# A change to a kernel

A Trainium2 kernel in raw Bass. Each change is traced through the code before it is run; then its result is given, and at the end why.

## The inputs

From the reference program:

~~~python
D_MODEL = 1024
BATCH = 1
SEQ = 2048
DEPTH = 1
CHUNK = 64
N_META = 16
LEAD_PAD = CHUNK - N_META
EPS = 1e-6
MIX_WIDTH = D_MODEL
M_HEADS = 4
M_WIDTH = MIX_WIDTH // 2
M_HEAD_DIM = M_WIDTH // M_HEADS
CONV_K = 4
G_HEADS = 4
G_WIDTH = MIX_WIDTH - M_WIDTH
G_V_DIM = G_WIDTH // G_HEADS
G_K_DIM = G_V_DIM // 2
G_K_WIDTH = G_HEADS * G_K_DIM
G_RANK = 16
G_TAU = 16.0
N_GROUPS = 4
EXPERTS_PER_GROUP = 8
N_EXPERTS = N_GROUPS * EXPERTS_PER_GROUP
TOP_K = 2
D_EXPERT = D_MODEL // 4
EXPERT_BLOCK = 128
IN_SPLITS = (2 * M_WIDTH, M_WIDTH, M_WIDTH, M_HEADS, M_HEADS, G_K_WIDTH, G_K_WIDTH, G_WIDTH, G_WIDTH, G_RANK)
IN_WIDTH = sum(IN_SPLITS)
F32 = jnp.float32
kernel_name = "hybrid_mlstm_gla_hiermoe"
_drawn_inputs = setup_inputs
def setup_inputs(seed: int = 0) -> dict:
    key = jax.random.key(seed)
    ks = jax.random.split(key, 24)
    nrm = lambda k, shape, scale: jax.random.normal(k, shape, F32) * scale
    gains = lambda k, shape: 1.0 + nrm(k, shape, 0.02)
    gate_b = jnp.stack([nrm(ks[6], (DEPTH, M_HEADS), 0.1),
                        jnp.linspace(3.0, 6.0, M_HEADS, dtype=F32) + nrm(ks[7], (DEPTH, M_HEADS), 0.1)], axis=1)
    return {
        "x": nrm(ks[0], (BATCH, SEQ, D_MODEL), 1.0),
        "meta_tokens": nrm(ks[1], (N_META, D_MODEL), 1.0),
        "norm1_g": gains(ks[2], (DEPTH, D_MODEL)),
        "w_in": nrm(ks[3], (DEPTH, D_MODEL, IN_WIDTH), D_MODEL ** -0.5),
        "conv_w": nrm(ks[4], (DEPTH, CONV_K, 2 * M_WIDTH), CONV_K ** -0.5),
        "conv_b": nrm(ks[5], (DEPTH, 2 * M_WIDTH), 0.02),
        "gate_b": gate_b,
        "m_norm_g": gains(ks[8], (DEPTH, M_WIDTH)),
        "a_w2": nrm(ks[9], (DEPTH, G_RANK, G_K_WIDTH), G_RANK ** -0.5),
        "a_b": nrm(ks[10], (DEPTH, G_K_WIDTH), 0.1),
        "g_norm_g": gains(ks[11], (DEPTH, G_WIDTH)),
        "w_out": nrm(ks[12], (DEPTH, MIX_WIDTH, D_MODEL), MIX_WIDTH ** -0.5),
        "norm2_g": gains(ks[13], (DEPTH, D_MODEL)),
        "wr_g": nrm(ks[14], (DEPTH, D_MODEL, N_GROUPS), D_MODEL ** -0.5),
        "br_g": nrm(ks[15], (DEPTH, N_GROUPS), 0.01),
        "wr_e": nrm(ks[16], (DEPTH, D_MODEL, N_EXPERTS), D_MODEL ** -0.5),
        "br_e": nrm(ks[17], (DEPTH, N_EXPERTS), 0.01),
        "w_gate": nrm(ks[18], (DEPTH, N_EXPERTS, D_MODEL, D_EXPERT), D_MODEL ** -0.5),
        "w_up": nrm(ks[19], (DEPTH, N_EXPERTS, D_MODEL, D_EXPERT), D_MODEL ** -0.5),
        "w_down": nrm(ks[20], (DEPTH, N_EXPERTS, D_EXPERT, D_MODEL), D_EXPERT ** -0.5),
        "final_norm_g": gains(ks[21], (D_MODEL,)),
    }
def setup_inputs(seed=0):
    import zlib
    import numpy as np
    out = dict(_drawn_inputs(seed))
    spreads = {}
    factors = {'conv_b': 4.298,
     'm_norm_g': 12.048,
     'g_norm_g': 9.703,
     'br_g': 64.0,
     'br_e': 19.248,
     'final_norm_g': 7.541,
     'norm2_g': 4.149}
    for name, (base, spread) in spreads.items():
        noise = np.random.default_rng([zlib.crc32(name.encode()), seed]).standard_normal(out[name].shape)
        drawn = base * np.exp(spread * noise) if base else spread * noise
        out[name] = __import__('jax').numpy.asarray(drawn.astype(out[name].dtype))
    for name, factor in factors.items():
        out[name] = (out[name] * factor).astype(out[name].dtype)
    return out
~~~

## The kernel

This version passes the check below. Parts that the changes do not touch are left out, as marked.

~~~python
import math
from contextlib import ExitStack
import concourse.bass as bass
from concourse import mybir
D_MODEL, SEQ, N_META = 1024, 2048, 16
EPS = 1e-6
M_HEADS, M_DIM, CONV_K = 4, 128, 4
G_HEADS, G_V, G_K, G_RANK, G_TAU = 4, 128, 64, 16, 16.0
M_WIDTH, G_WIDTH, G_KW = M_HEADS * M_DIM, G_HEADS * G_V, G_HEADS * G_K
N_GROUPS, PER_GROUP = 4, 8
N_EXPERTS = N_GROUPS * PER_GROUP
TOP_K, D_EXPERT = 2, 256
P = 128
KT = D_MODEL // P
CHUNKS = 1 + SEQ // P
# ... lines 16 to 30 left out
S_Q, S_K, S_QKG, S_V, S_O, S_VG, S_GG, S_MISC, S_CODE = [sum(hi - lo for lo, hi in W_SOURCES[:i])
                                                         for i in range(len(W_SOURCES))]
LN_QK = math.log(M_DIM ** -0.5 / 4)
LEVELS = [64, 32, 16, 8, 4, 2, 1]
# ... lines 35 to 60 left out
    if isinstance(index, int):
        return dram[index]
    return dram[bass.ds(index, 1)].rearrange("o p c -> (o p) c")
def place(nc, start, sizes):
    views, pos = {}, 0
    for name, size, dt in sizes:
        views[name] = nc.alloc_sbuf_tensor_at(name, [P, size], dt, offset=start + 4 * pos)[:, :]
        pos += size
    assert pos <= KT * IN_WIDTH
    return views
def router_views(nc, start):
    pairs = [(name + str(p), D_MODEL, dt) for name, dt in (("yT_", F32), ("h_", F32), ("y_hi", F32R), ("y_lo", F32R),
                                                           ("xn2_", F32)) for p in range(2)]
    views = place(nc, start, [("w_lo", KT * D_MODEL, F32R), ("w_hi", KT * D_MODEL, F32R)] + pairs +
# ... lines 75 to 80 stand in the diff
    ctx = ExitStack()
    with ctx:
        def sb(name, shape, dt=F32):
            return ctx.enter_context(nc.sbuf_tensor(name, shape, dt))
        def sem(name):
            return ctx.enter_context(nc.semaphore(name))
        w_in = c_all["region"][:, :].rearrange("p (k n) -> p k n", k=KT)
        a_w2 = sb("a_w2_sb", [G_RANK, G_KW])
        gate_bi = sb("gate_bi", [M_HEADS, 1])
        gate_bf = sb("gate_bf", [M_HEADS, 1])
        x_in = sb("x_in", [P, D_MODEL])
        xn = sb("xn", [P, D_MODEL])
        xss = sb("xss", [P, 1])
        xms = sb("xms", [P, 1])
# ... lines 95 to 111 left out
        cols = sb("cols", [P, 3 * M_HEADS])
# ... lines 113 to 128 left out
        xl = sb("xl", [P, len(LEVELS), 2, P])
        khat = sb("khat", [P, 2 * P])
        aT = sb("aT", [P, G_HEADS, P])
        s_st = sb("s_state", [P, 2, G_V])
        sq = qs[:, :, :].rearrange("p a b -> p (a b)")
        ss8 = sb("ss8", [P, M_HEADS + G_HEADS])
        ms8 = sb("ms8", [P, M_HEADS + G_HEADS])
        rs8 = sb("rs8", [P, M_HEADS + G_HEADS])
        cmask = sb("cmask", [P, P])
        lmask = sb("lmask", [P, len(LEVELS) + 1, P], U8)
        sel = sb("sel", [M_HEADS, M_HEADS, P])
        ones_gk = sb("ones_gk", [P, P])
        y = acc[:, :, :].rearrange("p a b -> p (a b)")
# ... lines 142 to 148 stand in the diff
        consts, masks, consts_v, x_zeroed = sem("consts"), sem("masks"), sem("consts_v"), sem("x_zeroed")
        x_loaded, x_ss, x_rs, xn_ready = sem("x_loaded"), sem("x_ss"), sem("x_rs"), sem("xn_ready")
        xT_ready, xnT_ready = sem("xT_ready"), sem("xnT_ready")
        q_ready, q_out, k_ready, k_out = sem("q_ready"), sem("q_out"), sem("k_ready"), sem("k_out")
        qkg_ready, qkg_out = sem("qkg_ready"), sem("qkg_out")
        v_ready, v_out, o_ready, o_out = sem("v_ready"), sem("v_out"), sem("o_ready"), sem("o_out")
        vg_ready, vg_out = sem("vg_ready"), sem("vg_out")
        gg_ready, gg_tanh, gate_done = sem("gg_ready"), sem("gg_tanh"), sem("gate_done")
        misc_ready, misc_out = sem("misc_ready"), sem("misc_out")
        gT_ready, gates_x, codeT_out = sem("gT_ready"), sem("gates_x"), sem("codeT_out")
        la_ready, gx_ready = sem("la_ready"), sem("gx_ready")
        ln_m, ln_g = sem("ln_m"), sem("ln_g")
        rows_ready, rows_exp = sem("rows_ready"), sem("rows_exp")
# ... lines 162 to 168 left out
        num_ready, h_ready, cu_ready, c_done = sem("num_ready"), sem("h_ready"), sem("cu_ready"), sem("c_done")
# ... lines 170 to 175 left out
        w_out_hi, w_out_lo = sem("w_out_hi"), sem("w_out_lo")
        c_all["mixer_sems"] = range(w_loaded[0].num, w_out_lo.num + 1)
        block = ctx.enter_context(nc.Block())
        N_LOOP = (CHUNKS - 3) // 2
        def chunk_program(eng, mix, before_last=None):
# ... lines 181 to 184 left out
            mix(CHUNKS - 2, (CHUNKS - 2) % 2)
            if before_last:
                before_last()
            mix(CHUNKS - 1, (CHUNKS - 1) % 2)
# ... lines 189 to 192 left out
        def is_last(c):
            return isinstance(c, int) and c == CHUNKS - 1
        @block.sync
        def _(sp):
# ... lines 197 to 209 left out
            for i, (lo, hi) in enumerate(W_SOURCES):
                sp.dma_start(w_in[:, :, pos:pos + hi - lo], w_rows[:, :, lo:hi]).then_inc(w_loaded[min(i, 7)], 16)
                pos += hi - lo
            sp.wait_ge(xn_ready, 1)
            sp.dma_start(x_in[:, :], at(t["x"], 0)).then_inc(x_loaded, 16)
            def mix(c, par):
                if not (isinstance(c, int) and c + 2 >= CHUNKS):
# ... lines 217 to 220 left out
            def before_last():
                sp.wait_ge(misc_ready, CHUNKS)
                w_out = t["w_out"].rearrange("(k p) n -> p k n", p=P)
                raw = views["w_raw"].rearrange("p (k n) -> p k n", k=KT)
                for g in range(2):
                    ks = slice(g * KT // 2, (g + 1) * KT // 2)
                    sp.dma_start(raw[:, ks, :], w_out[:, ks, :]).then_inc(w_out_loaded[g], 16)
                for p in range(2):
                    sp.dma_start(views[f"yT_{p}"], at(t["yT"], 1 + p)).then_inc(c_all["y_loaded"][p], 16)
                    sp.dma_start(views[f"h_{p}"], at(t["x"], p)).then_inc(c_all["x_loaded"][p], 16)
            chunk_program(sp, mix, before_last)
            sp.wait_ge(yT_stored, 16 * CHUNKS)
        @block.gpsimd
        def _(pool):
# ... lines 235 to 257 left out
            for i, half in enumerate(LEVELS):
                size = 2 * half
                m = lmask_f.rearrange("p (b h r) -> p b h r", h=2, r=half)
# ... lines 261 to 265 left out
                link(pool.affine_select(out=lmask_f.rearrange("p (b r) -> p b r", r=size),
                                        in_=lmask_f.rearrange("p (b r) -> p b r", r=size), compare_op=ALU.is_ge,
                                        fill=0.0, base=half - 1, pattern=[[size, P // size], [0, size]],
# ... lines 269 to 276 left out
            def mix(c, par):
                if not (isinstance(c, int) and c + 2 >= CHUNKS):
# ... lines 279 to 285 left out
            def before_last():
                for k in range(KT):
                    at_k = slice(k * D_MODEL, (k + 1) * D_MODEL)
                    pool.wait_ge(w_out_hi, k + 1)
                    pool.tensor_tensor(views["w_lo"][:, at_k], views["w_raw"][:, at_k],
                                       views["w_hi"][:, at_k].bitcast(F32), ALU.subtract).then_inc(w_out_lo, 1)
                pool.wait_ge(w_out_lo, KT)
            chunk_program(pool, mix, before_last)
        @block.scalar
        def _(act):
# ... lines 296 to 300 left out
            def x_norm(m):
# ... lines 302 to 308 left out
                nc.scalar.activation(xn[:, :], x_in[:, :], ACT.Copy, scale=xrs[:, :]).then_inc(xn_ready, 1)
            def out_q(m, par):
                act.wait_ge(q_ready, m + 1)
                nc.scalar.activation(conv_in[par][:, 0:4, CONV_K - 1:], bank[0][:, :].rearrange("p (a b) -> p a b", a=4),
                                     ACT.Copy).then_inc(q_out, 1)
            def out_k(m, par):
                act.wait_ge(k_ready, m + 1)
                nc.scalar.activation(conv_in[par][:, 4:8, CONV_K - 1:], bank[1][:, :].rearrange("p (a b) -> p a b", a=4),
                                     ACT.Copy).then_inc(k_out, 1)
            def out_qkg(m, par):
                act.wait_ge(qkg_ready, m + 1)
                b = bank[0][:, :].rearrange("p (a b) -> p a b", a=4)
                nc.scalar.activation(qg[par][:, :, :], b[:, 0:2, :], ACT.Copy, scale=G_K ** -0.5).then_inc(act_seq, 1)
                n[0] += 1
                nc.scalar.activation(kg[par][:, :, :], b[:, 2:4, :], ACT.Copy).then_inc(qkg_out, 1)
            def out_v(m, par):
                act.wait_ge(v_ready, m + 1)
                nc.scalar.activation(v_aug[par][:, :, 0:M_DIM], bank[1][:, :].rearrange("p (a b) -> p a b", a=4),
                                     ACT.Copy).then_inc(v_out, 1)
            def out_o(m, par):
                act.wait_ge(o_ready, m + 1)
                nc.scalar.activation(o_th[par][:, :], bank[0][:, :], ACT.Tanh, scale=0.5).then_inc(o_out, 1)
            def out_vg(m, par):
                act.wait_ge(vg_ready, m + 1)
                nc.scalar.activation(vg[par][:, :], bank[1][:, :], ACT.Copy).then_inc(vg_out, 1)
# ... lines 334 to 336 left out
            def out_misc(m, par):
                act.wait_ge(misc_ready, m + 1)
                nc.scalar.activation(misc[par][:, :], bank[4][:, 0:MISC], ACT.Copy).then_inc(misc_out, 1)
# ... lines 340 to 344 left out
            def mix(c, par):
                last, nxt = is_last(c), 1 - par
# ... lines 347 to 354 left out
                if not last:
                    link(nc.scalar.activation(conv_in[nxt][:, :, 0:CONV_K - 1], conv_in[par][:, :, P:], ACT.Copy))
# ... lines 357 to 373 left out
                if not last:
# ... lines 375 to 379 left out
                act.wait_ge(cols_ready, c + 1)
                for h in range(M_HEADS):
                    e = nc.scalar.activation(em[:, h, :], em[:, h, :], ACT.Exp, bias=cols[:, h:h + 1])
                    if h < M_HEADS - 1:
                        link(e)
                e.then_inc(em_exp, 1)
                act.wait_ge(kgt_ready, c + 1)
                nc.scalar.activation(khat[:, :], bank[5][:, 0:2 * P], ACT.Copy).then_inc(khat_out, 1)
                if last:
                    for k in range(KT):
                        if k % (KT // 2) == 0:
                            act.wait_ge(w_out_loaded[k // (KT // 2)], 16)
                        w_k = views["w_raw"][:, k * D_MODEL:(k + 1) * D_MODEL]
# ... lines 393 to 398 stand in the diff
                        x_norm(c + 2)
                    out_v(c + 1, nxt)
                act.wait_ge(h_ready, c + 1)
                nc.scalar.activation(sq, y[:, 0:M_WIDTH], ACT.Square).then_inc(sqm_ready, 1)
                if not last:
                    out_o(c + 1, nxt)
                act.wait_ge(og_ready, c + 1)
                for odd in range(2):
                    e = nc.scalar.activation(em[:, odd::2, :], bank[6 + odd][:, 0:2 * P].rearrange("p (a b) -> p a b", a=2),
                                             ACT.Square)
                    if odd == 0:
                        link(e)
                e.then_inc(sqg_ready, 1)
                if not last:
                    out_vg(c + 1, nxt)
                act.wait_ge(yT_ready, c + 1)
                for half in range(2):
                    e = nc.scalar.activation(yT[:, 4 * half:4 * half + 4, :],
                                             bank[2 + half][:, :].rearrange("p (a b) -> p a b", a=4), ACT.Copy)
                    if half == 0:
                        link(e)
                e.then_inc(yT_out, 1)
                if not last:
# ... lines 422 to 431 left out
        def _(pe):
            def channels(dst, col, tiles):
                for i in range(tiles):
                    for k in range(KT):
                        mm = nc.tensor.matmul(dst[:, i * P:(i + 1) * P], w_in[:, k, col + i * P:col + (i + 1) * P],
                                              xnT[:, k, :], start=(k == 0), stop=(k == KT - 1))
                return mm
            def tokens(dst, col, width):
                for k in range(KT):
                    mm = nc.tensor.matmul(dst, xnT[:, k, :], w_in[:, k, col:col + width],
# ... lines 442 to 452 left out
            def p_q(m):
                first(m, 0)
                pe.wait_ge(xnT_ready, m + 1)
                wait(pe, gate_done, m)
                channels(bank[0], S_Q, 4).then_inc(q_ready, 1)
            def p_k(m):
                first(m, 1)
                wait(pe, vg_out, m)
# ... lines 461 to 469 left out
            def p_o(m):
                first(m, 4)
                pe.wait_ge(qkg_out, m + 1)
                tokens(bank[0][:, :], S_O, M_WIDTH).then_inc(o_ready, 1)
# ... lines 474 to 496 left out
            def mix(c, par):
                last = is_last(c)
# ... lines 499 to 503 left out
                wait(pe, h_ready, c)
# ... lines 505 to 508 left out
                if not last:
# ... lines 510 to 527 left out
                if not last:
# ... lines 529 to 539 left out
                if not last:
# ... lines 541 to 545 left out
                for g, (levels, banks) in enumerate(LEVEL_GROUPS):
                    if g >= 2:
                        pe.wait_ge(lvl_done, g - 1)
                    for k, i in enumerate(levels):
                        for h in range(G_HEADS):
                            part = slice(G_K * (h % 2), G_K * (h % 2) + G_K)
                            if i < len(LEVELS):
                                k_side, q_side = xl[part, i, h // 2, :], second(xl[part, i, h // 2, :], i)
                                col = (2 * k + h // 2) * (P // 2)
                                dst = bank[banks[h % 2]][:, col:col + P // 2].rearrange("p (b r) -> p b r", r=LEVELS[i])
                            else:
                                k_side, q_side = kg[par][part, h // 2, :], qg[par][part, h // 2, :]
                                dst = bank[banks[h % 2]][:, (h // 2) * P:(h // 2 + 1) * P]
                            mm = nc.tensor.matmul(dst, k_side, q_side, start=True, stop=True)
                    mm.then_inc(lvl_ready, 1)
                    if g == 1 and not last:
# ... lines 562 to 565 left out
                for h in range(M_HEADS):
                    dst = bank[3 + 2 * (h // 2)][:, (h % 2) * 256:(h % 2) * 256 + M_DIM + 1]
                    nc.tensor.matmul(dst, pT[:, h, :], v_aug[par][:, h, :], start=True, stop=False)
                    mm = nc.tensor.matmul(dst, qs[:, h, :], c_st[:, h, :], start=False, stop=True)
                mm.then_inc(num_ready, 1)
                pe.wait_ge(kw_ready, c + 1)
                for h in range(M_HEADS):
                    dst = bank[4 - 2 * (h // 2)][:, (h % 2) * 256:(h % 2) * 256 + M_DIM + 1]
                    mm = nc.tensor.matmul(dst, kw[:, h, :], v_aug[par][:, h, :], start=True, stop=True)
                mm.then_inc(cu_ready, 1)
                if not last:
                    p_o(c + 1)
                pe.wait_ge(lvl_done, len(LEVEL_GROUPS))
                pe.sem_clear(lvl_done)
                wait(pe, s_done, c)
                for h in range(G_HEADS):
                    part = slice(G_K * (h % 2), G_K * (h % 2) + G_K)
                    dst = bank[6 + h % 2][:, (h // 2) * P:(h // 2 + 1) * P]
                    nc.tensor.matmul(dst, aT[:, h, :], vg[par][:, h * P:(h + 1) * P], start=True, stop=False)
                    mm = nc.tensor.matmul(dst, qi[part, h // 2, :], s_st[part, h // 2, :], start=False, stop=True)
                mm.then_inc(og_ready, 1)
                pe.wait_ge(h_ready, c + 1)
                for j in range(2):
                    mm = nc.tensor.matmul(bank[3][:, j * 2 * P:(j + 1) * 2 * P], khat[:, j * P:(j + 1) * P],
                                          vg[par][:, j * 2 * P:(j + 1) * 2 * P], start=True, stop=True)
# ... lines 591 to 596 stand in the diff
                for k in range(KT):
                    mm = nc.tensor.transpose(bank[2 + k // 4][:, (k % 4) * P:(k % 4 + 1) * P], y[:, k * P:(k + 1) * P],
                                             ident[:, :])
                mm.then_inc(yT_ready, 1)
                if not last:
                    p_gg(c + 1)
                    if not (isinstance(c, int) and c + 2 >= CHUNKS):
                        pe.wait_ge(yT_out, c + 1)
                        x_T(c + 2)
                    p_misc(c + 1)
            chunk_program(pe, mix)
        @block.vector
        def _(v):
            n = [0]
# ... lines 611 to 631 left out
            def out_xT(m):
                v.wait_ge(xT_ready, m + 1)
                wait(v, misc_ready, m)
                for half in range(2):
                    g = vec[:, R_NORM1 + 4 * half:R_NORM1 + 4 * half + 4]
                    e = nc.vector.tensor_tensor(xnT[:, 4 * half:4 * half + 4, :],
                                                bank[2 + half][:, :].rearrange("p (a b) -> p a b", a=4),
                                                g.unsqueeze(2).to_broadcast([P, 4, P]), ALU.mult)
                    if half == 0:
                        step(e)
                e.then_inc(xnT_ready, 1)
            def out_gate(m, par):
                v.wait_ge(gg_tanh, m + 1)
                nc.vector.scalar_tensor_tensor(gate2[par][:, :], gate2[par][:, :], 1.0, bank[0][:, :],
                                               ALU.add, ALU.mult).then_inc(gate_done, 1)
# ... lines 647 to 650 left out
            def mix(c, par):
                last, nxt = is_last(c), 1 - par
# ... lines 653 to 655 left out
                if not last:
# ... lines 657 to 690 left out
                link(nc.vector.scalar_tensor_tensor(rows["lf"][:, :], rows["fg"][:, :], 0.0, rows["l"][:, :],
                                                    ALU.min, ALU.subtract))
# ... lines 693 to 698 left out
                step(nc.vector.tensor_tensor(rows["a"][:, :], rows["ig2"][:, :], rows["b"][:, :], ALU.subtract))
                nc.vector.tensor_tensor(rows["c"][:, :], rows["b"][:, :], m_row[par][:, :],
                                        ALU.subtract).then_inc(rows_ready, 1)
                v.wait_ge(ln_g, c + 1)
                link(nc.vector.scalar_tensor_tensor(gx[:, :, :], gx[:, :, :], 0.0, gl[:, :, :], ALU.min, ALU.subtract))
# ... lines 704 to 710 left out
                for i, half in enumerate(LEVELS):
                    size = 2 * half
                    g = gb[:, :, :].rearrange("p j (b r) -> p j b r", r=size)
                    e = nc.vector.tensor_tensor(xl[:, i, :, :].rearrange("p j (b r) -> p j b r", r=size), g,
                                                g[:, :, :, half - 1:half].to_broadcast([P, 2, P // size, size]),
                                                ALU.subtract)
# ... lines 717 to 723 left out
                nc.vector.tensor_copy(cols[:, :], bank[5][:, 2 * P:2 * P + 3 * M_HEADS]).then_inc(cols_ready, 1)
# ... lines 725 to 732 left out
                nc.vector.tensor_tensor(kw[:, :, :], bank[2][:, :].rearrange("p (a b) -> p a b", a=4),
                                        cols[:, 2 * M_HEADS:].unsqueeze(2).to_broadcast([P, M_HEADS, P]),
                                        ALU.mult).then_inc(kw_ready, 1)
                v.wait_ge(ediff_ready, c + 1)
                for i, half in enumerate(LEVELS):
                    for side, src in ((0, kg), (1, qg)):
                        xv = xl[:, i, :, :].rearrange("p j (b h r) -> p j b h r", h=2, r=half)[:, :, :, side, :]
                        sv = src[par][:, :, :].rearrange("p j (b h r) -> p j b h r", h=2, r=half)[:, :, :, side, :]
# ... lines 741 to 748 left out
                for g, (levels, banks) in enumerate(LEVEL_GROUPS):
                    v.wait_ge(lvl_ready, g + 1)
                    for k, i in enumerate(levels):
                        settle()
                        for odd in range(2):
                            if i < len(LEVELS):
                                dst = second(aT[:, odd::2, :], i)
                                mask = second(lmask[:, i, :], i).unsqueeze(1).to_broadcast([P, 2, P // 2 // LEVELS[i], LEVELS[i]])
                                src = bank[banks[odd]][:, k * P:(k + 1) * P].rearrange("p (a b r) -> p a b r", a=2, r=LEVELS[i])
                            else:
                                dst = aT[:, odd::2, :]
                                mask = lmask[:, i, :].unsqueeze(1).to_broadcast([P, 2, P])
                                src = bank[banks[odd]][:, 0:2 * P].rearrange("p (a b) -> p a b", a=2)
                            e = nc.vector.copy_predicated(dst, mask, src)
                            if i == levels[-1] and odd == 1:
                                e.then_inc(lvl_done, 1)
                            else:
                                step(e)
# ... lines 767 to 772 stand in the diff
                    step(nc.vector.scalar_tensor_tensor(r4[:, 2 * b:2 * b + 2], den[b], -1.0,
                                                        cols[:, M_HEADS + 2 * b:M_HEADS + 2 * b + 2], ALU.mult, ALU.max))
                settle()
                for b in range(2):
                    step(nc.vector.tensor_tensor(r4[:, 2 * b:2 * b + 2], den[b], r4[:, 2 * b:2 * b + 2], ALU.max))
                settle()
                link(nc.vector.reciprocal(ri4[:, :], r4[:, :]))
                for b in range(2):
                    e = nc.vector.tensor_tensor(
                        y[:, b * 256:(b + 1) * 256].rearrange("p (a b) -> p a b", a=2),
                        bank[3 + 2 * b][:, :].rearrange("p (a b) -> p a b", a=2)[:, :, 0:M_DIM],
                        ri4[:, 2 * b:2 * b + 2].unsqueeze(2).to_broadcast([P, 2, M_DIM]), ALU.mult)
                    if b == 0:
                        step(e)
                e.then_inc(h_ready, 1)
# ... lines 788 to 802 left out
                for h in range(G_HEADS):
                    part, j = slice(G_K * (h % 2), G_K * (h % 2) + G_K), h // 2
# ... lines 805 to 810 left out
                v.wait_ge(h_ready, c + 1)
# ... lines 812 to 824 left out
                if not last:
# ... lines 826 to 833 left out
def router_phase(nc, t, c, h_all, logits):
    ctx = ExitStack()
    with ctx:
        def sb(name, shape, dt=F32):
            return ctx.enter_context(nc.sbuf_tensor(name, shape, dt))
        def sem(name):
            return ctx.enter_context(nc.semaphore(name))
        views = c["views"]
        yT, h, y_hi, y_lo = [[views[f"{n}{p}"] for p in range(2)] for n in ("yT_", "h_", "y_hi", "y_lo")]
        xn = [views[f"xn2_{p}"].rearrange("q (k p) -> q k p", k=KT) for p in range(2)]
        sq, zeros = views["squares"], views["zeros"]
        w_hi, w_lo = [views[n].rearrange("p (k n) -> p k n", k=KT) for n in ("w_hi", "w_lo")]
        wr = sb("wr", [P, KT, N_GROUPS + N_EXPERTS])
        br = sb("br", [P, N_GROUPS + N_EXPERTS])
        xT = sb("xn2T", [P, KT, P])
# ... lines 849 to 861 stand in the diff
        pool_seq = sem("pool_seq2")
        block = ctx.enter_context(nc.Block())
        def tiles(eng, body):
            with eng.Fori(0, TILES // 2 - 1) as j:
                for p in range(2):
                    body(j * 2 + p, j, p)
            for p in range(2):
                body(TILES - 2 + p, TILES // 2 - 1, p)
        def within(i, ahead):
            return not (isinstance(i, int) and i + ahead >= TILES)
        @block.sync
        def _(sp):
            sp.dma_start(g2[:, :], t["norm2_g"].partition_broadcast(P)).then_inc(g_loaded, 16)
            sp.dma_start(wr[:, :, 0:N_GROUPS], t["wr_g"].rearrange("(p k) n -> p k n", k=KT)).then_inc(r_loaded, 16)
            sp.dma_start(wr[:, :, N_GROUPS:], t["wr_e"].rearrange("(p k) n -> p k n", k=KT)).then_inc(r_loaded, 16)
            sp.dma_start(br[:, 0:N_GROUPS], t["br_g"].partition_broadcast(P)).then_inc(r_loaded, 16)
            sp.dma_start(br[:, N_GROUPS:], t["br_e"].partition_broadcast(P)).then_inc(r_loaded, 16)
            sp.wait_ge(zeroed, 1)
            def body(i, j, p):
                if within(i, 2):
                    sp.wait_ge(y_lo_out, i + 1)
                    sp.dma_start(yT[p], at(t["yT"], i + 3)).then_inc(y_loaded[p], 16)
                sp.wait_ge(xn_ready, i + 1)
                sp.dma_start(at(t["xn2"], i), xn[p].rearrange("q k p -> q (k p)")).then_inc(xn_free[p], 16)
                if within(i, 2):
                    sp.wait_ge(h_kept, i + 1)
# ... lines 888 to 929 left out
        @block.scalar
        def _(act):
            def high(i, j, p):
                act.wait_ge(y_loaded[p], (j + 1) * 16)
                wait(act, o_ready, i - 1)
                wait(act, y_lo_out, i - 1)
                nc.scalar.activation(y_hi[p], yT[p], ACT.Copy).then_inc(y_hi_out, 1)
            def square(i, j, p):
                act.wait_ge(h_ready, i + 1)
                wait(act, rs_ready, i)
                nc.scalar.activation(sq, h[p], ACT.Square, scale=D_MODEL ** -0.5, accum_out=ss[:, :]).then_inc(ss_ready, 1)
            def route(i, j, p):
                for half in range(2):
# ... lines 943 to 950 stand in the diff
                    high(i + 2, j + 1, p)
                route(i, j, p)
                if within(i, 1):
                    square(i + 1, j + p, 1 - p)
# ... lines 955 to 982 stand in the diff
                                             c["ident"][:, :])
                    if k % 4 == 3:
                        mm.then_inc(xT_ready, 1)
                if within(i, 1):
                    project2(i + 1, j + p, 1 - p)
                pe.wait_ge(xT_out, i * 2 + 2)
                pe.wait_ge(lg_free, i + 1)
                for k in range(KT):
# ... lines 991 to 996 stand in the diff
            def low(i, j, p):
                v.wait_ge(y_hi_out, i + 1)
                nc.vector.tensor_tensor(y_lo[p], yT[p], y_hi[p].bitcast(F32), ALU.subtract).then_inc(y_lo_out, 1)
            def residual(i, j, p):
                v.wait_ge(x_loaded[p], (j + 1) * 16)
                v.wait_ge(o1_ready, i + 1)
                nc.vector.tensor_tensor(h[p][:, 0:512], h[p][:, 0:512], bank[2 * p][:, :], ALU.add).then_inc(h1_ready, 1)
                v.wait_ge(o_ready, i + 1)
                nc.vector.tensor_tensor(h[p][:, 512:], h[p][:, 512:], bank[2 * p + 1][:, :], ALU.add).then_inc(h_ready, 1)
            def normed(i, j, p):
                v.wait_ge(rs_ready, i + 1)
                v.wait_ge(h1_ready, i + 1)
                v.wait_ge(h_ready, i + 1)
                v.wait_ge(xn_free[p], j * 16 + 1)
                nc.vector.scalar_tensor_tensor(xn[p], h[p].rearrange("t (p k) -> t k p", k=KT), rs[:, :],
                                               g2[:, :].rearrange("t (p k) -> t k p", k=KT),
                                               ALU.mult, ALU.mult).then_inc(xn_ready, 1)
# ... lines 1014 to 1023 stand in the diff
                if within(i, 2):
                    low(i + 2, j + 1, p)
                if within(i, 1):
                    residual(i + 1, j + p, 1 - p)
                    normed(i + 1, j + p, 1 - p)
                v.wait_ge(lg_ready, i + 1)
                dst = logits[:, i, :] if isinstance(i, int) else logits[:, bass.ds(i, 1), :].rearrange("p o c -> p (o c)")
                nc.vector.tensor_tensor(dst, bank[6][:, 0:N_GROUPS + N_EXPERTS], br[:, :], ALU.add).then_inc(lg_free, 1)
                if within(i, 1):
                    kept(i + 1, j + p, 1 - p)
            tiles(v, body)
            v.wait_ge(lg_free, TILES + 1)
def experts_phase(nc, t, c, h_all, logits):
    ctx = ExitStack()
    with ctx:
        def sb(name, shape, dt=F32):
            return ctx.enter_context(nc.sbuf_tensor(name, shape, dt))
        def sem(name):
            return ctx.enter_context(nc.semaphore(name))
# ... lines 1043 to 1070 left out
        cnt_i = sb("cnt_i", [P, E], I32)
        pad_end = sb("pad_end", [P, E])
        start = sb("start", [P, E])
        blk = xT_all[0:1, :, :].rearrange("p a (b e) -> p (a b) e", e=E)
        exp_f = sb("exp_f", [1, NB])
        exp_i = sb("exp_i", [1, BLOCKS], I32)
        free_i = sb("free_i", [1, E], I32)
        nblk_i = sb("nblk_i", [1, 1], I32)
        pos_hot = xg_all[:, :, :].rearrange("p a (b q) -> p (a b) q", q=P)
        blk_hot = y_all[:, :, :].rearrange("p a (b q) -> p (a b) q", q=NB)
        pos_f = [sb(f"pos_f{i}", [P, NT]) for i in range(2)]
        blk_i = [sb(f"blk_i{i}", [P, NT], I32) for i in range(2)]
        blk_f = [sb(f"blk_f{i}", [P, NT]) for i in range(2)]
        sid = sb("sid", [P, NB + XG], I32)
# ... lines 1085 to 1091 stand in the diff
                                                                    sem("rank_ready"), sem("exm"), sem("exm_done"))
        sid_out = sem("sid_out")
        xg_loaded = [sem(f"xg_loaded{r}") for r in range(XG)]
        xt_ready, xT_out, gu_ready, sg_ready, h_ready = (sem("xt_ready"), sem("xT_out3"), sem("gu_ready"),
                                                         sem("sg_ready"), sem("h_ready3"))
        ht_ready, hT_out, d_ready, ya_out, yb_out = sem("ht_ready"), sem("hT_out"), sem("d_ready"), sem("ya_out"), sem("yb_out")
        yb_free = [sem(f"yb_free{p}") for p in range(2)]
        got = [sem(f"got{r}") for r in range(RING)]
        sum_ready, fss_ready, frs_ready, o_ready = sem("sum_ready"), sem("fss_ready"), sem("frs_ready"), sem("o_ready3")
        o_stored = [sem(f"o_stored{r}") for r in range(RING)]
        dve_seq, pool_seq = sem("dve_seq3"), sem("pool_seq3")
        block = ctx.enter_context(nc.Block())
        def blocks(eng, body):
            n = eng.value_load(nblk_i[0:1, 0:1], min_val=SEQ * TOP_K // P, max_val=BLOCKS - 3)
# ... lines 1106 to 1115 left out
        def _(sp):
# ... lines 1117 to 1137 left out
            for i in range(NT):
                sp.wait_ge(o_ready, i + 1)
# ... lines 1140 to 1143 left out
        def _(pool):
# ... lines 1145 to 1179 left out
            for i in range(NT):
# ... lines 1181 to 1183 left out
                wait(pool, o_ready, i - 1)
# ... lines 1185 to 1188 left out
        def _(act):
# ... lines 1190 to 1194 left out
            def silu(b, p):
                act.wait_ge(gu_ready, b + 1)
                wait(act, h_ready, b)
                nc.scalar.activation(sg[:, :], bank[2 + p][:, 0:D_EXPERT], ACT.Silu).then_inc(sg_ready, 1)
            silu(0, 0)
            def body(b, j, q):
# ... lines 1201 to 1203 left out
                nc.scalar.activation(hidT[:, :, :], bank[4][:, 0:2 * P].rearrange("p (a b) -> p a b", a=2),
                                     ACT.Copy).then_inc(hT_out, 1)
                act.wait_ge(d_ready, b + 1)
                act.wait_ge(yb_free[1 - p], (j * 2 + q // 2) * 16 + 1)
                nc.scalar.activation(yb[1 - p][:, 0:512], bank[5][:, :], ACT.Copy).then_inc(ya_out, 1)
# ... lines 1209 to 1219 left out
        def _(pe):
# ... lines 1221 to 1254 left out
            def body(b, j, q):
                p = (1 + q) % 2
                gate_up(b, p)
                pe.wait_ge(h_ready, b)
# ... lines 1259 to 1265 left out
                for half in range(2):
                    for i in range(2):
                        w = w_all[:, bass.ds(slot * (3 * KT) + (2 * KT + (i * D_MODEL + half * 512) // D_EXPERT), 2), :]
                        mm = nc.tensor.matmul(bank[5 + half][:, :], hidT[:, i, :], w.rearrange("p o f -> p (o f)"),
# ... lines 1270 to 1273 left out
        def _(v):
# ... lines 1275 to 1295 left out
            TT(gt, lg, mx[0][:, :].unsqueeze(2).to_broadcast([P, NT, G]), ALU.subtract).then_inc(exm, 1)
# ... lines 1297 to 1304 left out
            TT(ex[:, :], mx[2][:, :], mx[1][:, :], ALU.subtract).then_inc(exm, 1)
# ... lines 1306 to 1317 left out
            link(TT(start[:, :], pad_end[:, :], cnt[:, :], ALU.subtract))
# ... lines 1319 to 1354 left out
            def out_x(b, q):
                v.wait_ge(xt_ready, b + 1)
                wait(v, gu_ready, b - 1)
                for half in range(2):
                    e = nc.vector.tensor_copy(xT[q][:, 4 * half:4 * half + 4, :],
                                              bank[half][:, :].rearrange("p (a b) -> p a b", a=4))
                    if half == 0:
                        e.then_inc(dve_seq, 1)
                e.then_inc(xT_out, 1)
            def hidden(b, p):
                v.wait_ge(sg_ready, b + 1)
                TT(hid[p][:, :, :], sg[:, :].rearrange("t (q j) -> t j q", j=2),
                   bank[2 + p][:, D_EXPERT:].rearrange("t (q j) -> t j q", j=2), ALU.mult).then_inc(h_ready, 1)
# ... lines 1368 to 1383 left out
            for i in range(NT):
# ... lines 1385 to 1389 left out
                if i:
                    finish(nc, v, gf, sums, frs, frs_ready, o_ready, sum_ready, i - 1)
            finish(nc, v, gf, sums, frs, frs_ready, o_ready, sum_ready, NT - 1)
def finish(nc, v, gf, sums, frs, frs_ready, o_ready, sum_ready, i):
    a = sums[:, i % RING, 0:D_MODEL]
    v.wait_ge(frs_ready, i + 1)
    v.wait_ge(sum_ready, i + 1)
    nc.vector.scalar_tensor_tensor(a, a, frs[:, i % 2:i % 2 + 1], gf, ALU.mult, ALU.mult).then_inc(o_ready, 1)
def build(nc, t):
    t = dict(t)
    t["yT"] = nc.dram_tensor("yT_dram", (CHUNKS, P, D_MODEL), F32).ap()
    t["xn2"] = nc.dram_tensor("xn2_dram", (TILES, P, D_MODEL), F32).ap()
    t["y_slots"] = nc.dram_tensor("y_slots", (NB, P, D_MODEL), F32).ap()
    ctx = ExitStack()
    with ctx:
        def sb(name, shape, dt=F32):
            return ctx.enter_context(nc.sbuf_tensor(name, shape, dt))
        c = {"vec": sb("vec", [P, R_ALL]), "ident": sb("ident", [P, P]), "mhalf": sb("mhalf", [P, M_HEADS + G_HEADS]),
             "eps_col": sb("eps_col", [P, 1])}
# ... lines 1409 to 1416 stand in the diff
        c["zero"], c["zero_i"] = sb("zero", [P, 1]), sb("zero_i", [P, 1], I32)
        c["tri"], c["ones"] = sb("tri", [P, P]), sb("ones", [P, P])
        c["iota_e"], c["iota_g"] = sb("iota_e", [P, N_EXPERTS]), sb("iota_g", [P, N_GROUPS])
        c["iota_b"], c["iota_p"] = sb("iota_b", [P, NB]), sb("iota_p", [P, P])
        c["tok"] = sb("tok", [P, TILES])
        router_phase(nc, t, c, h_all, logits)
        experts_phase(nc, t, c, h_all, logits)
_WEIGHTS = ["norm1_g", "w_in", "conv_w", "conv_b", "gate_b", "m_norm_g", "a_w2", "a_b", "g_norm_g", "w_out", "norm2_g",
            "wr_g", "br_g", "wr_e", "br_e", "w_gate", "w_up", "w_down"]
_ROWS = {"norm1_g", "conv_b", "m_norm_g", "a_b", "g_norm_g", "norm2_g", "br_g", "br_e"}
def kernel(**inputs):
    import concourse.bacc as bacc
    import numpy as np
    from concourse.bass_utils import run_bass_kernel_spmd
# ... lines 1431 to 1444 left out
~~~

## The check

Each version is built for the chip and then run in the instruction-level simulator with its race detector on. The run must end, and the outputs must be finite and agree with the reference within bounds. A version can fail by a data race, a semaphore race, a deadlock, NaN or inf, wrong values, a read of memory that it has not written, or a refusal by the build. The simulator fills memory that was never written with NaN and refuses most reads of bytes that still belong to an earlier tile. The race detector takes semaphore waits and drains, with what follows from them, as order. Queue order serves between TensorE's matmuls and transposes, except in the row-tile case below; on another engine it does not order a compute instruction's write after an earlier compute instruction's read, whatever the distance. It also counts as data races, when nothing orders them, two engines on one PSUM bank and 32-partition quadrant, reads included; two matmuls from different row tiles of one tiling mode into one bank and quadrant; and two Pool instructions in which different Q7 cores both read or both write the same 16 partitions, the cores being counted from each operand's start partition. A wait on an engine's compute instruction covers its earlier compute instructions. Most reads of SBUF or PSUM bytes last written under another tensor's name are refused, padding included.

## Change 1, to the kernel above

~~~diff
--- before.py
+++ after.py
@@ -75,6 +75,14 @@
                   [("squares", D_MODEL, F32), ("zeros", D_MODEL, F32)])
     views.update(place(nc, start, [("w_raw", KT * D_MODEL, F32)]))
     return views
+def project_half(nc, dst, y_hi, y_lo, w_hi, w_lo, half):
+    cols = slice(half * 512, half * 512 + 512)
+    for k in range(KT):
+        hi, lo = y_hi[:, k * P:(k + 1) * P], y_lo[:, k * P:(k + 1) * P]
+        nc.tensor.matmul(dst, hi, w_hi[:, k, cols], start=(k == 0), stop=False)
+        nc.tensor.matmul(dst, hi, w_lo[:, k, cols], start=False, stop=False)
+        mm = nc.tensor.matmul(dst, lo, w_hi[:, k, cols], start=False, stop=(k == KT - 1))
+    return mm
 def mixer_phase(nc, t, c_all):
     vec, ident, mhalf, eps_col = c_all["vec"], c_all["ident"], c_all["mhalf"], c_all["eps_col"]
     views = c_all["views"]
@@ -142,7 +150,7 @@
         yT = cth
         lmask_f = em[:, 0, :]
         vrows = em[0:R_ALL, 1, :]
-        bank = [ctx.enter_context(nc.psum_tensor(f"bank{i}", [P, 512], F32)) for i in range(8)]
+        bank = c_all["bank"]
         w_loaded = [sem(f"w_loaded{i}") for i in range(8)]
         vec_loaded, small_loaded = sem("vec_loaded"), sem("small_loaded")
         vec_T, vec_ready = sem("vec_T"), sem("vec_ready")
@@ -393,6 +401,9 @@
                         link(nc.scalar.activation(w_k, w_k, ACT.Copy, scale=vec[:, R_MG + k:R_MG + k + 1]))
                         nc.scalar.activation(views["w_hi"][:, k * D_MODEL:(k + 1) * D_MODEL], w_k,
                                              ACT.Copy).then_inc(w_out_hi, 1)
+                    for p in range(2):
+                        act.wait_ge(c_all["y_loaded"][p], 16)
+                        nc.scalar.activation(views[f"y_hi{p}"], views[f"yT_{p}"], ACT.Copy).then_inc(c_all["y_hi_out"], 1)
                 if not last:
                     out_qkg(c + 1, nxt)
                     if not (isinstance(c, int) and c + 2 >= CHUNKS):
@@ -591,6 +602,15 @@
                 mm.then_inc(su_ready, 1)
                 if not last:
                     p_vg(c + 1)
+                if last:
+                    pe.wait_ge(w_out_lo, KT)
+                    pe.wait_ge(c_all["y_lo_out"], 1)
+                    pe.wait_ge(gate_done, CHUNKS)
+                    pe.wait_ge(vg_out, CHUNKS)
+                    w_hi, w_lo = [views[w].rearrange("p (k n) -> p k n", k=KT) for w in ("w_hi", "w_lo")]
+                    for half in range(2):
+                        project_half(nc, bank[half][:, :], views["y_hi0"], views["y_lo0"], w_hi, w_lo,
+                                     half).then_inc(c_all["o1_ready" if half == 0 else "o_ready"], 1)
                 pe.wait_ge(y_ready, c + 1)
                 pe.wait_ge(c_done, c + 1)
                 pe.wait_ge(s_done, c + 1)
@@ -767,6 +787,11 @@
                     if g < len(LEVEL_GROUPS) - 1:
                         v.wait_ge(lvl_done, g + 1)
                 v.sem_clear(lvl_ready)
+                if last:
+                    for p in range(2):
+                        v.wait_ge(c_all["y_hi_out"], p + 1)
+                        nc.vector.tensor_tensor(views[f"y_lo{p}"], views[f"yT_{p}"], views[f"y_hi{p}"].bitcast(F32),
+                                                ALU.subtract).then_inc(c_all["y_lo_out"], 1)
                 v.wait_ge(num_ready, c + 1)
                 den = [bank[3 + 2 * b][:, :].rearrange("p (a b) -> p a b", a=2)[:, :, M_DIM] for b in range(2)]
                 for b in range(2):
@@ -849,13 +874,12 @@
         g2 = sb("g2", [P, D_MODEL])
         iota_i = sb("iota_i", [P, P], I32)
         ss, ms, rs = sb("ss2", [P, 1]), sb("ms2", [P, 1]), sb("rs2", [P, 1])
-        bank = [ctx.enter_context(nc.psum_tensor(f"rbank{i}", [P, 512], F32)) for i in range(8)]
+        bank = c["bank"]
         y_loaded, x_loaded = c["y_loaded"], c["x_loaded"]
         r_loaded, g_loaded, zeroed, zeros_stored = sem("wr_loaded"), sem("g2_loaded"), sem("zeroed"), sem("zeros_stored")
         xn_free = [sem(f"xn2_free{p}") for p in range(2)]
-        y_hi_out, y_lo_out = sem("y_hi_out"), sem("y_lo_out")
-        o1_ready, o_ready, h1_ready, h_ready, h_kept = (sem("o1_ready"), sem("o2_ready"), sem("h1_ready"), sem("h2_ready"),
-                                                        sem("h2_kept"))
+        y_hi_out, y_lo_out, o1_ready, o_ready = c["y_hi_out"], c["y_lo_out"], c["o1_ready"], c["o_ready"]
+        h1_ready, h_ready, h_kept = sem("h1_ready"), sem("h2_ready"), sem("h2_kept")
         ss_ready, rs_ready, xn_ready = sem("ss2_ready"), sem("rs2_ready"), sem("xn2_ready")
         xT_ready, xT_out, lg_ready = sem("x2T_ready"), sem("x2T_out"), sem("lg_ready")
         lg_free = sem("lg_free")
@@ -943,8 +967,6 @@
                     act.wait_ge(xT_ready, i * 2 + (half + 1))
                     nc.scalar.activation(xT[:, 4 * half:4 * half + 4, :],
                                          bank[4 + half][:, :].rearrange("p (a b) -> p a b", a=4), ACT.Copy).then_inc(xT_out, 1)
-            high(0, 0, 0)
-            high(1, 0, 1)
             square(0, 0, 0)
             def body(i, j, p):
                 if within(i, 2):
@@ -955,28 +977,14 @@
             tiles(act, body)
         @block.tensor
         def _(pe):
-            pe.wait_ge(r_loaded, 64)
             pe.sem_inc(lg_free, 1)
-            def project(i, j, p, half):
-                for k in range(KT):
-                    cols = slice(half * 512, half * 512 + 512)
-                    hi, lo = y_hi[p][:, k * P:(k + 1) * P], y_lo[p][:, k * P:(k + 1) * P]
-                    dst = bank[2 * p + half][:, :]
-                    nc.tensor.matmul(dst, hi, w_hi[:, k, cols], start=(k == 0), stop=False)
-                    nc.tensor.matmul(dst, hi, w_lo[:, k, cols], start=False, stop=False)
-                    mm = nc.tensor.matmul(dst, lo, w_hi[:, k, cols], start=False, stop=(k == KT - 1))
-                return mm
             def project1(i, j, p):
                 pe.wait_ge(y_lo_out, i + 1)
                 wait(pe, h_ready, i - 1)
-                project(i, j, p, 0).then_inc(o1_ready, 1)
+                project_half(nc, bank[2 * p][:, :], y_hi[p], y_lo[p], w_hi, w_lo, 0).then_inc(o1_ready, 1)
             def project2(i, j, p):
-                project(i, j, p, 1).then_inc(o_ready, 1)
-            project1(0, 0, 0)
-            project2(0, 0, 0)
+                project_half(nc, bank[2 * p + 1][:, :], y_hi[p], y_lo[p], w_hi, w_lo, 1).then_inc(o_ready, 1)
             def body(i, j, p):
-                if within(i, 1):
-                    project1(i + 1, j + p, 1 - p)
                 pe.wait_ge(xn_ready, i + 1)
                 for k in range(KT):
                     mm = nc.tensor.transpose(bank[4 + k // 4][:, (k % 4) * P:(k % 4 + 1) * P], xn[p][:, k, :],
@@ -991,6 +999,10 @@
                     mm = nc.tensor.matmul(bank[6][:, 0:N_GROUPS + N_EXPERTS], xT[:, k, :], wr[:, k, :],
                                           start=(k == 0), stop=(k == KT - 1))
                 mm.then_inc(lg_ready, 1)
+                if within(i, 2):
+                    project1(i + 2, j + 1, p)
+            project1(1, 0, 1)
+            pe.wait_ge(r_loaded, 64)
             tiles(pe, body)
         @block.vector
         def _(v):
@@ -1014,10 +1026,8 @@
             def kept(i, j, p):
                 dst = h_all[:, i, :] if isinstance(i, int) else h_all[:, bass.ds(i, 1), :].rearrange("p o c -> p (o c)")
                 nc.vector.tensor_tensor(dst, h[p], c["zero"][:, 0:1].to_broadcast([P, D_MODEL]), ALU.add).then_inc(h_kept, 1)
-            low(0, 0, 0)
-            low(1, 0, 1)
+            residual(0, 0, 0)
             v.wait_ge(g_loaded, 16)
-            residual(0, 0, 0)
             normed(0, 0, 0)
             kept(0, 0, 0)
             def body(i, j, p):
@@ -1085,7 +1095,7 @@
         cur = [sb(f"cur{r}", [P, 1], I32) for r in range(XG)]
         fsq, gf = xg_all[:, 0, :], xg_all[:, 1, :]
         fss, fms, frs = sb("fss", [P, 1]), sb("fms", [P, 1]), sb("frs", [P, 2])
-        bank = [ctx.enter_context(nc.psum_tensor(f"ebank{i}", [P, 512], F32)) for i in range(8)]
+        bank = c["bank"]
         w_loaded = [sem(f"expert_loaded{i}") for i in range(SLOTS)]
         hot_ready, sid_ready, gf_loaded, xg_done = sem("hot_ready"), sem("sid_ready"), sem("gf_loaded"), sem("xg_done")
         tables, oh_ready, rank_ready, exm, exm_done = (sem("tables"), sem("oh_ready"),
@@ -1409,8 +1419,11 @@
         start = -(-nc.sbuf_base // 32) * 32
         c.update({"region": sb("region", [P, KT * IN_WIDTH]), "views": router_views(nc, start)})
         assert nc.sbuf_base >= start + 4 * KT * IN_WIDTH
+        c["bank"] = [ctx.enter_context(nc.psum_tensor(f"bank{i}", [P, 512], F32)) for i in range(8)]
         for name in ("y_loaded", "x_loaded"):
             c[name] = [ctx.enter_context(nc.semaphore(f"{name}_router{p}")) for p in range(2)]
+        for name in ("y_hi_out", "y_lo_out", "o1_ready", "o_ready"):
+            c[name] = ctx.enter_context(nc.semaphore(f"{name}_router"))
         mixer_phase(nc, t, c)
         h_all = sb("h_all", [P, TILES, D_MODEL])
         logits = sb("logits", [P, TILES, N_GROUPS + N_EXPERTS])
~~~

### Trace

1. The hunks in order.
- `project_half`: new helper, 24 matmuls into one `dst`, `start` on the first only.
- Mixer `bank = c_all["bank"]`: PSUM names shared.
- ScalarE, last chunk: waits on `y_loaded[p]`, writes `y_hi0`, `y_hi1`, increments `y_hi_out`.
- TensorE, last chunk: four waits, projects tile 0 into `bank[0]`, `bank[1]`, increments `o1_ready`, `o_ready`.
- VectorE, last chunk: waits on `y_hi_out`, writes `y_lo0`, `y_lo1`, increments `y_lo_out`.
- Router: shared `bank`; four semaphores come from `c`.
- Router ScalarE: `high(0,0,0)`, `high(1,0,1)` removed.
- Router TensorE: `project1` moved to the end of the body as tile i+2; prologue `project1(1,0,1)`; `r_loaded` wait moved after it.
- Router VectorE: `low(0)`, `low(1)` removed; `residual(0)` moved before the `g_loaded` wait.
- Experts: shared `bank`.
- `build`: eight banks, four semaphores allocated.

2. Constants: KT = 8, CHUNKS = 17, last c = 16, TILES taken as 16 (SEQ / P; its line is left out). `router_views` lays over `region`: `w_lo` floats 0–8191, `w_hi` 8192–16383, then five 1024-float views per p up to 26623. `w_raw` is placed at the same `start`, so it aliases `w_lo`.

3. ScalarE write of `y_hi{p}`. These bytes belonged to `w_in`. Are all TensorE reads of `w_in` finished? SP does `sp.wait_ge(misc_ready, CHUNKS)` before the `yT_{p}` DMA, and ScalarE waits `y_loaded[p] >= 16` on that DMA. `p_misc(16)` follows `p_gg(16)` and is the last `w_in` reader in chunk 15; TensorE queue order covers the earlier ones. The chain closes it. `yT_{p}` is written under its own name by that DMA. Operands and dtypes match the removed `high`: F32 in, F32R out, SBUF.

4. VectorE write of `y_lo{p}`. `v.wait_ge(y_hi_out, p + 1)` gives 1 and 2, from ordered ScalarE increments. That wait carries the DMA completion and the `misc_ready` chain. The two subtracts touch disjoint views. Neighbours on VectorE (`copy_predicated` into `aT`, the `den` ops) share no bytes with them.

5. Can the new mixer waits form a cycle at c = 16? VectorE waits `y_hi_out` before `num_ready` and before its `h_ready` increment. ScalarE reaches the `y_hi` copies after `cols_ready`, `kgt_ready`, `w_out_loaded` and `y_loaded`, and before `act.wait_ge(h_ready, c + 1)`. `cols_ready` is incremented by VectorE earlier in its stream. SP's `before_last` needs `misc_ready` = 17, raised in chunk 15. TensorE lines 499–545 are mostly left out; ScalarE waited on `kgt_ready` at that place before, ahead of `ediff`-dependent and level work in the printed order. No printed wait of ScalarE up to that point depends on VectorE work after `sem_clear(lvl_ready)`.

6. TensorE waits at c = 16. `w_out_lo >= 8`: Pool's `before_last` needs only `w_out_hi` = 1..8 from ScalarE, issued before the `h_ready` wait. It orders `w_lo` (last written by Pool under that name) and, through `w_out_hi`, `w_hi`. `y_lo_out >= 1` orders `y_lo0` and, by step 4, `y_hi0`. Pool runs `before_last` ahead of `mix(16)`, and its work for `y_ready` comes later or elsewhere, so holding TensorE here before `y_ready` blocks nothing upstream.

7. Banks 0 and 1 at c = 16: who read them last? Bank 0 cycles q, qkg, o, gg; the last reader is `out_gate`, reading `bank[0]` after `gg_tanh`, incrementing `gate_done`. `p_q(m)` uses `wait(pe, gate_done, m)`, so chunks 0..m-1 give m, and chunks 0..16 give 17 = CHUNKS. Bank 1 ends on `out_vg`; `wait(pe, vg_out, m)` in `p_k` gives the same count, 17. `out_vg(16)` is issued in chunk 15. The call of `out_gate` is left out; its definition needs only `gg_tanh`. Does the level loop use banks 0 or 1? `LEVEL_GROUPS` is left out. TensorE has already passed `pe.wait_ge(lvl_done, len(LEVEL_GROUPS))`, so those readers are finished in either case. After the projection the printed chunk-16 accesses are banks 2, 3, 6, 7; lines 788–833 are partly left out.

8. Accumulation: `start=(k == 0)` on the first matmul clears the bits of that bank alone, as the Trainium skill, "PSUM — Partial Sum Buffer", states; each half has its own bank of 512 fp32, so no group clears another. `residual(0)` later reads `bank[0]`, `bank[1]` under the same tensor names, which the shared list secures.

9. Semaphore counts entering the router: `y_hi_out` = 2, `y_lo_out` = 2, `o1_ready` = 1, `o_ready` = 1. Are they wiped with `mixer_sems`? That range runs from `w_loaded[0]` to `w_out_lo`, both allocated inside `mixer_phase`, while the four are allocated before it, beside `y_loaded`. `low(2)` waits `y_hi_out >= 3`, raised by `high(2)`. SP at i = 0 waits `y_lo_out >= 1` before overwriting `yT_0`; VectorE's subtract was the last reader and followed ScalarE's read.

10. Router TensorE order: P1(1); body 0: transposes(0), P2(1), logits(0), P1(2); body 1: transposes(1), P2(2), logits(1), P1(3). At i = 14: P2(15), no P1; i = 15: neither. `o1_ready` and `o_ready` each reach 16 in tile order. Parity: `project1(i + 2, j + 1, p)` writes `bank[2p]`; one body later `project2(i + 1, .., 1 - p)` has the same tile parity and writes `bank[2p + 1]`. Consistent.

11. Bank reuse: P1(2) waits `h_ready >= 1`, so `residual(0)` has read banks 0 and 1 (the `h_ready` instruction covers the earlier `h1_ready` one). P2(2) follows in queue order. Middle: P1(9) waits `h_ready >= 8`, that is `residual(7)`, banks 2 and 3. P1(1) uses `wait(pe, h_ready, 0)` and writes bank 2, last read by the mixer's `yT` copy; the block boundary lies between, and tile 1 wrote bank 2 with no further wait on mixer readers in the old order either, after only router waits. The boundary code is the builder's.

12. `y_hi[p]` reuse: `high(i+2)` waits `o_ready >= i+1` (P2(i) done reading) and `y_lo_out >= i+1`. `low(i+2)` inherits this through `y_hi_out >= i+3`. P1(i+2) waits `y_lo_out >= i+3`. Closed.

13. Router cycle? TensorE body i ends needing `low(i+2)`; VectorE issues it before `residual(i+1)` and `lg_ready`, needing `high(i+2)`, which needs P2(i), issued in body i-1, and `y_loaded`. SP loads tile i+2 after `y_lo_out >= i+1`, but after its body i-1 waits `xn_ready >= i`, `h_kept >= i`, met in VectorE body i-2. `residual(i+1)` needs P2(i+1), issued after transposes(i), which need `xn_ready >= i+1` from the previous body. Every wait points backward.

14. Moved waits: `wr` is first read by logits(0), after `r_loaded >= 64`. `br` is read after `lg_ready`, which follows it. `sem_inc(lg_free, 1)` now precedes the load wait; only TensorE and the final VectorE wait use it in the printed lines. `residual(0)` does not read `g2`; `normed(0)` still follows `g_loaded`. `residual(0)` waits `x_loaded[0] >= 16`.

15. Space: eight banks once instead of three scoped sets; four semaphores live longer through the mixer, a small growth.

16. Weighing: no printed line yields a race, cycle or stale read. The riskiest new access is the last-chunk write into `bank[0]`/`bank[1]`, closed by `pe.wait_ge(gate_done, CHUNKS)` and `pe.wait_ge(vg_out, CHUNKS)`. Residual doubt lies in the unprinted `out_gate` placement and the semaphore budget. The forecast is a pass.

Verdict before the run: it passes the check (chance of passing: 77 in 100).

### Result

The version passed the check.

## Why change 1 passed

A near version read memory that it had not written, or went out of bounds:

~~~text
RuntimeError: Attempt to read data for psum tensor rbank0 (id: 9) accessed memory that's potentially conflicting with
  - bank0 (line 153, 
~~~

From that version to this one:

~~~diff
--- before.py
+++ after.py
@@ -151,5 +151,5 @@
         lmask_f = em[:, 0, :]
         vrows = em[0:R_ALL, 1, :]
-        bank = [ctx.enter_context(nc.psum_tensor(f"bank{i}", [P, 512], F32)) for i in range(8)]
+        bank = c_all["bank"]
         w_loaded = [sem(f"w_loaded{i}") for i in range(8)]
         vec_loaded, small_loaded = sem("vec_loaded"), sem("small_loaded")
@@ -875,5 +875,5 @@
         iota_i = sb("iota_i", [P, P], I32)
         ss, ms, rs = sb("ss2", [P, 1]), sb("ms2", [P, 1]), sb("rs2", [P, 1])
-        bank = [ctx.enter_context(nc.psum_tensor(f"rbank{i}", [P, 512], F32)) for i in range(8)]
+        bank = c["bank"]
         y_loaded, x_loaded = c["y_loaded"], c["x_loaded"]
         r_loaded, g_loaded, zeroed, zeros_stored = sem("wr_loaded"), sem("g2_loaded"), sem("zeroed"), sem("zeros_stored")
@@ -1096,5 +1096,5 @@
         fsq, gf = xg_all[:, 0, :], xg_all[:, 1, :]
         fss, fms, frs = sb("fss", [P, 1]), sb("fms", [P, 1]), sb("frs", [P, 2])
-        bank = [ctx.enter_context(nc.psum_tensor(f"ebank{i}", [P, 512], F32)) for i in range(8)]
+        bank = c["bank"]
         w_loaded = [sem(f"expert_loaded{i}") for i in range(SLOTS)]
         hot_ready, sid_ready, gf_loaded, xg_done = sem("hot_ready"), sem("sid_ready"), sem("gf_loaded"), sem("xg_done")
@@ -1420,4 +1420,5 @@
         c.update({"region": sb("region", [P, KT * IN_WIDTH]), "views": router_views(nc, start)})
         assert nc.sbuf_base >= start + 4 * KT * IN_WIDTH
+        c["bank"] = [ctx.enter_context(nc.psum_tensor(f"bank{i}", [P, 512], F32)) for i in range(8)]
         for name in ("y_loaded", "x_loaded"):
             c[name] = [ctx.enter_context(nc.semaphore(f"{name}_router{p}")) for p in range(2)]
~~~

The change moves tile 0's output projection into the mixer's last chunk, so a PSUM result now crosses a phase boundary: `project_half(nc, bank[half][:, :], ...)` writes banks 0 and 1 in `mixer_phase`, and the router's `residual(0, 0, 0)` reads `bank[2 * p]` and `bank[2 * p + 1]` with p = 0. The deciding rule is the check's own: most reads of bytes last written under another tensor's name are refused. It holds here because `build` allocates `c["bank"]` once, and the mixer (`bank = c_all["bank"]`) and the router (`bank = c["bank"]`) use those same tensors.

The near version kept `bank{i}` in the mixer and `rbank{i}` in the router. Its message names that pair: a read of `rbank0` conflicting with `bank0`. The reader is not named; it is likely the first add of `residual(0, 0, 0)`, which reads `bank[0]` with no router matmul before it. Before the change, the router's own `project1(0, 0, 0)` wrote `rbank0` first, so separate names were harmless.

The writes are ordered after the mixer's last printed readers of those banks by `pe.wait_ge(gate_done, CHUNKS)` and `pe.wait_ge(vg_out, CHUNKS)`; the reads by the shared `o1_ready` and `o_ready`, each at 1 on entering the router. Whether the near version would harm a chip is not run.

The trace in hindsight. Step 8 decided it: it tied `residual(0)` to the same tensor names through the shared list, the line the near version lacked, though step 16 ranked the writes riskier. Step 14 is false in "only TensorE and the final VectorE wait use it": the VectorE body also increments `lg_free`, on the add of `bank[6]` and `br`. Steps 5 and 7 rested on left-out lines (TensorE's early `mix`, the `out_gate` call, parts of lines 788–833), step 11 on the builder's block boundary, step 2 on an assumed TILES = 16. The pass settles, for the simulator, the `out_gate` placement, the boundary and the semaphore budget.

To carry over. When a change moves a matmul into an earlier phase and leaves the reader of its PSUM result in a later phase, check that both phases use the same PSUM tensor and the same ready semaphores, not two allocations over the same banks.
